# A change to a kernel

A Trainium2 kernel in raw Bass. Each change is traced through the code before it is run; then its result is given, and at the end why.

## The inputs

From the reference program:

~~~python
D_MODEL = 1024
BATCH = 1
SEQ = 512
DEPTH = 2
DEC_BATCH = 8
DEC_SEQ = 1
PAST_LEN = 256
PAGE_SIZE = 128
N_A = DEPTH // 2
N_B = DEPTH - N_A
HEAD_DIM = 64
N_HEADS = D_MODEL // (2 * HEAD_DIM)
QK_DIM = N_HEADS * 2 * HEAD_DIM
V_DIM = N_HEADS * 2 * HEAD_DIM
D_FF = ((8 * D_MODEL // 3 + 255) // 256) * 256
CONV_WIDTH = 31
ROPE_THETA = 10000.0
Q_BLOCK = 128
EPS = 1e-6
LAMBDA_STD = 0.1
kernel_name = "yoco_conformer_diffattn_step"
_drawn_inputs = setup_inputs
def setup_inputs(seed: int = 0) -> dict:
    key = jax.random.key(seed)
    ks = jax.random.split(key, 32)
    n_pages = PAST_LEN // PAGE_SIZE
    n_pool = (DEC_BATCH * n_pages * 5) // 4
    f32 = jnp.float32
    nrm = lambda k, shape, s: jax.random.normal(k, shape, f32) * s
    gain = lambda k, shape: 1.0 + 0.02 * jax.random.normal(k, shape, f32)
    page_table = jax.random.permutation(ks[5], n_pool)[:DEC_BATCH * n_pages]
    page_table = page_table.reshape(DEC_BATCH, n_pages).astype(jnp.int32)
    return {
        "x_prompt": nrm(ks[0], (BATCH, SEQ, D_MODEL), 1.0),
        "x_sample": nrm(ks[1], (DEC_BATCH, DEC_SEQ, D_MODEL), 1.0),
        "state_conv": nrm(ks[2], (N_A, DEC_BATCH, CONV_WIDTH - 1, D_MODEL), 0.5),
        "cache_k": nrm(ks[3], (n_pool, PAGE_SIZE, N_HEADS, 2 * HEAD_DIM), 1.0),
        "cache_v": nrm(ks[4], (n_pool, PAGE_SIZE, N_HEADS, 2 * HEAD_DIM), 1.0),
        "page_table": page_table,
        "norm_ffn": gain(ks[6], (DEPTH, 2, D_MODEL)),
        "ffn_w_in": nrm(ks[7], (DEPTH, 2, D_MODEL, 2 * D_FF), D_MODEL ** -0.5),
        "ffn_w_out": nrm(ks[8], (DEPTH, 2, D_FF, D_MODEL), D_FF ** -0.5),
        "norm_mix": gain(ks[9], (DEPTH, D_MODEL)),
        "conv_w_in": nrm(ks[10], (N_A, D_MODEL, 2 * D_MODEL), D_MODEL ** -0.5),
        "conv_b_in": nrm(ks[11], (N_A, 2 * D_MODEL), 0.02),
        "conv_dw": nrm(ks[12], (N_A, CONV_WIDTH, D_MODEL), CONV_WIDTH ** -0.5),
        "conv_dw_b": nrm(ks[13], (N_A, D_MODEL), 0.02),
        "conv_ln_g": gain(ks[14], (N_A, D_MODEL)),
        "conv_ln_b": nrm(ks[15], (N_A, D_MODEL), 0.02),
        "conv_w_out": nrm(ks[16], (N_A, D_MODEL, D_MODEL), D_MODEL ** -0.5),
        "conv_b_out": nrm(ks[17], (N_A, D_MODEL), 0.02),
        "kv_norm": gain(ks[18], (D_MODEL,)),
        "w_kv": nrm(ks[19], (D_MODEL, QK_DIM + V_DIM), D_MODEL ** -0.5),
        "w_q": nrm(ks[20], (N_B, D_MODEL, QK_DIM), D_MODEL ** -0.5),
        "lambda_q1": nrm(ks[21], (N_B, HEAD_DIM), LAMBDA_STD),
        "lambda_k1": nrm(ks[22], (N_B, HEAD_DIM), LAMBDA_STD),
        "lambda_q2": nrm(ks[23], (N_B, HEAD_DIM), LAMBDA_STD),
        "lambda_k2": nrm(ks[24], (N_B, HEAD_DIM), LAMBDA_STD),
        "subln_g": gain(ks[25], (N_B, 2 * HEAD_DIM)),
        "w_o": nrm(ks[26], (N_B, V_DIM, D_MODEL), V_DIM ** -0.5),
        "norm_final": gain(ks[27], (D_MODEL,)),
    }
def setup_inputs(seed=0):
    import zlib
    import numpy as np
    out = dict(_drawn_inputs(seed))
    spreads = {}
    factors = {'norm_ffn': 3.76,
     'norm_mix': 2.667,
     'conv_b_in': 2.754,
     'conv_ln_g': 3.259,
     'conv_ln_b': 2.867,
     'kv_norm': 2.906,
     'lambda_q1': 4.077,
     'lambda_k1': 6.874,
     'subln_g': 41.346,
     'norm_final': 9.702,
     'conv_b_out': 5.392}
    for name, (base, spread) in spreads.items():
        noise = np.random.default_rng([zlib.crc32(name.encode()), seed]).standard_normal(out[name].shape)
        drawn = base * np.exp(spread * noise) if base else spread * noise
        out[name] = __import__('jax').numpy.asarray(drawn.astype(out[name].dtype))
    for name, factor in factors.items():
        out[name] = (out[name] * factor).astype(out[name].dtype)
    return out
~~~

## The kernel

This version passes the check below. Parts that the changes do not touch are left out, as marked.

~~~python
import math
from contextlib import ExitStack
import numpy as np
import concourse.bass as bass
from concourse import mybir
from concourse.alu_op_type import AluOpType as ALU
F32 = mybir.dt.float32
F32R = mybir.dt.float32r
BF16 = mybir.dt.bfloat16
I32 = mybir.dt.int32
ACT = mybir.ActivationFunctionType
AX = mybir.AxisListType
P = 128
D = 1024
KD = D // P
SEQ = 512
NS = 8
T = SEQ + NS
HALF = T // 2
FF = 2816
KF = FF // P
HEADS = 8
HD = 64
CW = 31
PAST = 256
PAGE = 128
NPG = PAST // PAGE
# ... lines 28 to 32 left out
MIX = KF - KD
NEG = -1.0e30
# ... lines 35 to 41 left out
C_ID, C_ROT, C_MASK, C_PAIR, C_EVEN, C_ODD = 0, P, 2 * P, 3 * P, 3 * P + HD, 3 * P + HD + 1
NCST = C_ODD + 1
# ... lines 44 to 46 left out
    def __init__(self, kind, tiles, chunks, per, weights, j=0):
        self.kind, self.tiles, self.chunks, self.per, self.weights, self.j = kind, tiles, chunks, per, weights, j
# ... lines 49 to 67 left out
    for ph in phases:
        ph.chunk0, ph.unit0, ph.pair0, ph.h0 = chunk, unit, pairs, h
# ... lines 70 to 73 left out
        if ph.kind in ("up", "conv_in", "k", "q"):
# ... lines 75 to 81 left out
def trunk(nc, xT, vec_d, cst_d, rope_d, lam_d, stateT, state, cache_k, cache_v, pages, w_in, w_out, c_in, c_out,
          w_kv, w_q, w_o, y_d, conv_d, new_state_d, k_d, v_d, vs_d):
    q_dram = nc.dram_tensor("q_dram", (NS, D), F32, kind="Internal").ap()
    phases = plan(w_in, w_out, c_in, c_out, w_kv, w_q, w_o)
    KIND = {}
    for ph in phases:
        KIND.setdefault(ph.kind, []).append(ph)
    last_phase = phases[-1]
    with ExitStack() as ctx:
        def sb(name, shape, dt=F32):
            return ctx.enter_context(nc.sbuf_tensor(name, shape, dt))
        def sem(name):
            return ctx.enter_context(nc.semaphore(name))
# ... lines 95 to 103 left out
        where = {}
# ... lines 105 to 115 left out
        t_gate = place("t_gate", [P, 2, T])
# ... lines 117 to 119 left out
        cst = place("cst", [P, NCST])
# ... lines 121 to 133 left out
        mx_s = place("mx_s", [P, 4])
# ... lines 135 to 143 left out
        XG, HH, HL = where["xg_hi"][0], where["h_hi"][0], where["h_lo"][0]
        room = MIX * T * 4
        def over(base, size, items):
            made, at = [], base
            for name, shape in items:
                made.append(place(name, shape, at=at))
                at = where[name][1]
            assert at <= base + size, (items, at - base - size)
            return made
        lam_row, lam_prod = over(HH, room, [("lam_row", [1, 4, HD]), ("lam_prod", [1, 2, HD])])
        conv, made_0 = over(HL, room, [("conv", [P, KD, T]), ("made_0", [P, ACT_TAPS - 1, SEQ])])
        glu, conv_b, tail, diag, made_1 = over(HH, room, [
            ("glu", [P, 2, CW - 1 + T]), ("conv_b", [P, SEQ]), ("tail", [P, KD, CW - 1 + NS]), ("diag", [P, 2, PE_TAPS, P]),
            ("made_1", [P, ACT_TAPS, SEQ])])
        STATE_TILES = 4
        past, = over(HH + (KF - STATE_TILES) * T * 4, STATE_TILES * T * 4, [("past", [P, KD, CW - 1, NS])])
        weighed, = over(where["sq"][0], 2 * T * 4, [("weighed", [P, CW - 1, NS])])
# ... lines 161 to 169 stand in the diff
        tg0 = where["t_gate"][0]
        qb, kprod = over(tg0, 6 * T * 4, [("qb", [P, 2, D]), ("kprod", [P, D])])
        av, = over(tg0, 2 * D * 4, [("av", [P, SEQ])])
        own, dec_o, dec_sq, dec_n, z_dec = over(where["sq"][0], T * 4, [
            (n, [P, HD]) for n in ("own", "dec_o", "dec_sq", "dec_n")] + [("z_dec", [P, NS, HEADS, 2])])
        at_dec = [place("at_dec0", [P, NS * HD], at=where["acc"][0]), place("at_dec1", [P, NS * HD], at=where["sq"][0] + T * 4)]
        K_SLOTS = [page[:, i, :] for i in range(4)]
        V_FIRST = [page[:, i, :] for i in range(4, 8)] + [page_4[:, :]]
        V_ALL = K_SLOTS + V_FIRST
        BATCH = NS // 2
        ps_all = ctx.enter_context(nc.psum_tensor("ps_all", [P, 8, 512], F32))
        unit = [ps_all[:, 2 * s:2 * s + 2, 0:HALF] for s in range(2)]
        ps_stat = ps_all[:, 4:6, 0:HALF]
        ps_rot = ps_all[:, 6:8, 0:HALF]
# ... lines 184 to 189 left out
        drained = sem("drained")
# ... lines 191 to 214 left out
        rope_done = sem("rope_done")
# ... lines 216 to 229 left out
        in_kt, in_vt = sem("in_kt"), sem("in_vt")
        vec_in = sem("vec_in")
        x_in = [sem(f"x_in{i}") for i in range(4)]
# ... lines 233 to 238 stand in the diff
        max_done = sem("max_done")
        exp_done = sem("exp_done")
        a_done = sem("a_done")
# ... lines 242 to 246 left out
        o_lo_made = sem("o_lo_made")
        kprod_done = sem("kprod_done")
        kred_done = sem("kred_done")
        d_new, d_scores, d_max, d_exp, d_weights = (sem(n) for n in ("d_new", "d_scores", "d_max", "d_exp", "d_weights"))
        d_turned, d_turned_read, d_out, d_squared, d_stat, d_normed = (
            sem(n) for n in ("d_turned", "d_turned_read", "d_out", "d_squared", "d_stat", "d_normed"))
# ... lines 253 to 271 left out
        def groups(engine, ph, body, first=False, last=False):
# ... lines 273 to 308 left out
        LN_DIRECT = 5
        ln_sq = [t_out[:, 0, :], t_out[:, 1, :], t_act[:, 1, :]]
        Q0 = KIND["q"][0].unit0
# ... lines 312 to 321 stand in the diff
            return diag[:, (m + i // PE_TAPS) % 2 if isinstance(m, int) else m, i % PE_TAPS, :]
        def v_slot(i):
            n = BATCH * NPG
            if i < n:
                return len(K_SLOTS) + i % len(V_FIRST), (i - len(V_FIRST) if i >= len(V_FIRST) else None)
            slot = i - n
            if slot < len(K_SLOTS):
                return slot, None
            first = slot - len(K_SLOTS)
            return slot, first + len(V_FIRST) if first + len(V_FIRST) < n else first
# ... lines 332 to 336 left out
        def _(sp):
            def load_chunk(ph, g, c):
                n = ph.chunk0 + 4 * g + c
                if not (isinstance(n, int) and n < 4):
                    wait_then_address(sp, weights_ready, n - 3)
                dst = raw[:, c, 0:ph.tiles * P].rearrange("p (k c) -> p k c", c=P)
                sp.dma_start(dst, ph.weights(g, c)).then_inc(raw_full[c], 16)
# ... lines 344 to 346 left out
            def load_page(i):
                if i >= len(K_SLOTS):
                    sp.wait_ge(kprod_done, i - len(K_SLOTS) + 1)
                s = i % len(K_SLOTS)
                sp.dma_start(K_SLOTS[s], page_of(i, cache_k)).then_inc(k_page_full[s], 16)
            def load_q(b):
                if b >= 2:
                    sp.wait_ge(kprod_done, NPG * (b - 1))
                sp.dma_start(qb[:, b % 2, :], q_dram[b:b + 1, :].broadcast_to([P, D])).then_inc(qb_full[b % 2], 16)
            def load_v_page(i):
                slot, before = v_slot(i)
                if slot < len(K_SLOTS) and before is None:
                    sp.wait_ge(kprod_done, NS * NPG)
                if before is not None:
                    sp.wait_ge(v_page_used, before + 1)
                sp.dma_start(V_ALL[slot], page_of(i, cache_v)).then_inc(v_page_full[i], 16)
            first_chunk = phases[0]
            sp.dma_start(vec[:, :], vec_d).then_inc(vec_in, 16)
            for i in range(len(x_in)):
                k = slice(i * KD // len(x_in), (i + 1) * KD // len(x_in))
                if i < 2:
                    half = slice(i * KD // 2, (i + 1) * KD // 2)
                    dst = raw[:, 0, i * KD // 2 * P:(i + 1) * KD // 2 * P].rearrange("p (k c) -> p k c", c=P)
                    sp.dma_start(dst, first_chunk.weights(0, 0)[:, half, :]).then_inc(raw_full[0] if i else first_half, 16)
                sp.dma_start(x[:, k, :], xT[:, k, :]).then_inc(x_in[i], 16)
            load_chunk(first_chunk, 0, 1)
            sp.dma_start(cst[:, :], cst_d).then_inc(inputs, 16)
            sp.dma_start(lam_row[0:1, :, :], lam_d).then_inc(inputs, 16)
            sp.dma_start(pages_s[0:1, :], pages).then_inc(inputs, 16)
            load_chunk(first_chunk, 0, 2)
            load_chunk(first_chunk, 0, 3)
            sp.dma_start(past[:, :, :, :], stateT).then_inc(in_state, 16)
            for ph in phases:
                if ph.kind == "o":
                    for c in range(4):
                        load_chunk(ph, 0, c)
# ... lines 383 to 393 stand in the diff
                    for i in range(len(V_FIRST), NS * NPG):
                        load_v_page(i)
                    for c in range(4):
                        load_chunk(ph, 1, c)
                elif ph.kind == "conv_in":
# ... lines 399 to 401 left out
                else:
                    groups(sp, ph, lambda g: [load_chunk(ph, g, c) for c in range(4)
                                              if not (ph is first_chunk and isinstance(g, int))], first=ph is first_chunk)
            sp.wait_ge(kv_out, N_KV_OUT)
            sp.wait_ge(out_done, N_OUT)
        @block.tensor
        def _(pe):
            def chunk(ph, g, c, between=(), tiles=None, halves=(0, 1)):
# ... lines 410 to 419 left out
                if part == 0 and not (isinstance(u, int) and u < 2):
                    pe.wait_ge(drained, u - 1)
                opening = isinstance(g, int) and g == 0 and (c < ph.per or ph.kind == "conv_out" and c == 1) and ph.kind != "v"
                last_v = ph.kind == "v" and g == ph.groups - 1 and c == 3
                for k in tiles:
# ... lines 425 to 439 left out
                    for i, (w, m) in enumerate(((w_hi, hi), (w_hi, lo), (w_lo, hi))):
                        for s in halves:
                            mm = nc.tensor.matmul(unit[slot][:, s, :], w[:, c % 2, k * P:(k + 1) * P],
# ... lines 443 to 448 left out
            def mean(m, src, out):
                for s in range(2):
                    mm = nc.tensor.matmul(out[:, s, :], ones_d[:, :], src[:, s * HALF:(s + 1) * HALF],
                                          start=m == 0, stop=m == KD - 1)
                return mm
            def tap_products(m):
# ... lines 455 to 458 left out
                for i in range(n):
                    if i % PE_TAPS == 0:
                        pe.wait_ge(diag_made, PE_TAPS * m + min(i + PE_TAPS, n))
                    mm = nc.tensor.matmul(ps_all[:, 4 + m % 2, :], diagonal(m, i), glu[:, m % 2, v + i:v + i + SEQ],
# ... lines 463 to 469 left out
            def layer_norm(made):
                tap_products(KD - 1)
                for m in range(KD - 3, KD):
                    mm = conv_mean(m)
# ... lines 474 to 480 left out
            def variance(sums, free):
# ... lines 482 to 486 left out
                for s in range(2):
                    mm = nc.tensor.matmul(ps_stat[:, s, :], ones_d[:, :], acc[:, s * HALF:(s + 1) * HALF], start=True, stop=True)
# ... lines 489 to 495 left out
            def turn_v(m):
# ... lines 497 to 501 left out
                for t in range(SEQ // P):
                    mm = nc.tensor.transpose(ps_all[:, 6, t * P:(t + 1) * P], t_gate[:, m % 2, t * P:(t + 1) * P],
                                             cst[:, C_ID:C_ID + P])
                mm.then_inc(v_turned, 1)
            def scores(s):
# ... lines 507 to 514 left out
                for c in range(2):
                    rows = slice(c * HD, (c + 1) * HD)
                    nc.tensor.matmul(ps_all[:, 2 * (s % 2) + c, 0:keys], qT[rows, h, t * P:(t + 1) * P],
                                     kT[rows, h, 0:keys], start=True, stop=False)
                for c in range(2):
                    mm = nc.tensor.matmul(ps_all[:, 2 * (s % 2) + c, keys - P:keys], ident_b[:, :], mask_b[:, :],
                                          start=False, stop=True)
                mm.then_inc(scores_done, 1)
            def turn_a(s):
# ... lines 524 to 526 left out
                for k in range(s % (SEQ // P) + 1):
                    mm = nc.tensor.transpose(ps_all[:, 4, k * P:(k + 1) * P],
                                             at_n[:, s % 2, k * P:(k + 1) * P], cst[:, C_ID:C_ID + P])
                mm.then_inc(aT_done, 1)
            def values(s):
# ... lines 532 to 535 left out
                for k in range(t + 1):
                    mm = nc.tensor.matmul(ps_all[:, 6, t * P:(t + 1) * P], aT[:, s % 2, k * P:(k + 1) * P],
                                          vT[:, h, k * P:(k + 1) * P], start=k == 0, stop=k == t)
                mm.then_inc(o_done, 1)
            def turn_o(h):
                pe.wait_ge(o_normed, h + 1)
                if h:
                    pe.wait_ge(o_lo_made, h)
                for t in range(SEQ // P):
# ... lines 545 to 571 stand in the diff
                pe.wait_ge(d_turned_read, b // BATCH + 1)
                pe.wait_ge(v_page_full[i], 16)
                for c in range(2):
                    mm = nc.tensor.matmul(ps_all[c * HD:(c + 1) * HD, 5, :], at_dec[g][:, b * HD:(b + 1) * HD],
                                          V_ALL[v_slot(i)[0]][:, c * SEQ:(c + 1) * SEQ],
                                          start=i == 0, stop=i == NS * NPG - 1)
                mm.then_inc(v_page_used, 1)
            def attention():
# ... lines 580 to 586 stand in the diff
                        scores(s + 2)
                    if s < STEPS:
# ... lines 589 to 611 stand in the diff
                pe.wait_ge(d_av_copied, 1)
                for h in range(HEADS):
                    at_f, c = h % 4 * P, h // 4
                    rows = slice(c * HD, (c + 1) * HD)
                    mm = nc.tensor.matmul(ps_all[:, 4 + c, h % 4 * NS:(h % 4 + 1) * NS], av[rows, at_f:at_f + P],
                                          cst[rows, C_ID + c * HD + h:C_ID + (c + 1) * HD:HEADS], start=True, stop=True)
                mm.then_inc(d_av_turned, 1)
                turn_o(HEADS - 1)
# ... lines 620 to 631 left out
            for ph in phases:
                if fresh(ph):
                    sums += KD
                def ramp():
                    half = KD // 2
# ... lines 637 to 683 left out
        def _(act):
# ... lines 685 to 691 left out
            def ahead(ph, g, c):
                to = coming(ph, g, c)
                if to:
                    round_hi(*to)
# ... lines 696 to 708 left out
            half = KD // 2 * P
# ... lines 710 to 774 left out
            def conv_in(ph):
# ... lines 776 to 821 left out
                for m in range(KD):
                    act.wait_ge(ln_scaled, m + 1)
                    nc.scalar.activation(t_act[:, m % 2, :], t_gate[:, m % 2, :], ACT.Silu, scale=col("ln_g", m),
                                         bias=col("ln_b", m)).then_inc(ln_done, 1)
# ... lines 826 to 832 left out
            def rotary(ph):
                r0, u0 = (0, K0) if ph.kind == "k" else (KD, Q0)
# ... lines 835 to 872 left out
            def attention():
                def exps(s):
# ... lines 875 to 878 left out
                    for c in range(2):
                        e = nc.scalar.activation(pr[:, s % 2, c, 0:keys], ps_all[:, 2 * (s % 2) + c, 0:keys], ACT.Exp,
                                                 bias=nmx[:, s % 2, c:c + 1],
                                                 accum_out=lsum[:, s // 4 % 2, s % 4, c:c + 1])
                    e.then_inc(exp_done, 1)
                def copy_q():
                    act.wait_ge(q_turned, 1)
                    for i in range(2):
                        nc.scalar.activation(kprod[0:NS, i * SEQ:(i + 1) * SEQ], ps_all[0:NS, 5 + 2 * i, :], ACT.Copy
                                             ).then_inc(q_copied, 1)
                    act.wait_ge(q_copied, 2)
                    act.dma_start(q_dram, kprod[0:NS, :]).then_inc(q_stored, 16)
                def head_hi(h):
                    act.wait_ge(o_turned, h + 1)
# ... lines 893 to 903 stand in the diff
                    if s < STEPS:
                        keys = (s % 4 + 1) * P
                        act.wait_ge(aT_done, s + 1)
                        nc.scalar.activation(aT[:, s % 2, 0:keys], ps_all[:, 4, 0:keys], ACT.Copy
                                             ).then_inc(aT_copied, 1)
                    if s - 1 in SCORES_AT:
# ... lines 910 to 916 stand in the diff
                        act.wait_ge(o_done, s)
                        o_t = ps_all[:, 6, t * P:(t + 1) * P]
                        nc.scalar.activation(junk[:, :], o_t, ACT.Square, accum_out=ssq[:, h % 2, t:t + 1])
                        nc.scalar.activation(o_raw[h % 2][:, t, :], o_t, ACT.Copy).then_inc(o_taken, 1)
                act.wait_ge(d_out, 1)
                nc.scalar.activation(dec_sq[:, :], dec_o[:, :], ACT.Square).then_inc(d_squared, 1)
                head_hi(HEADS - 1)
                act.wait_ge(d_normed, 1)
                nc.scalar.activation(h_hi[:, MIX:KF, SEQ:T], dec_n[:, :].rearrange("p (h b) -> p h b", h=HEADS),
                                     ACT.Copy, scale=sub_g[:, 0:1]).then_inc(o_hi_made, 1)
# ... lines 927 to 946 left out
        def _(dve):
            links = [0]
            def link(instruction):
                links[0] += 1
                instruction.then_inc(dve_self, 1)
                dve.wait_ge(dve_self, links[0])
# ... lines 953 to 959 left out
            def ahead(ph, g, c):
                to = coming(ph, g, c)
                if to:
                    split_lo(*to)
# ... lines 964 to 986 left out
            half = KD // 2 * P
# ... lines 988 to 1099 left out
            def conv_in(ph):
# ... lines 1101 to 1142 left out
                for i in range(1, KD - LN_DIRECT):
# ... lines 1144 to 1146 left out
                    nc.vector.tensor_tensor(acc[:, :], acc[:, :] if i > 1 else ln_sq[0], ln_sq[i], ALU.add).then_inc(ln_summed, 1)
# ... lines 1148 to 1152 left out
                for m in range(KD):
                    nc.vector.tensor_tensor(t_gate[:, m % 2, :], conv[:, m, :], rstd[:, :], ALU.mult).then_inc(ln_scaled, 1)
# ... lines 1155 to 1157 left out
            def rotary(ph):
                r0 = 0 if ph.kind == "k" else KD
                cs = cs_k if ph.kind == "k" else cs_q
                def sine(r):
                    dve.wait_ge(swapped[r % 2], 64 * (r // 2 + 1))
                    nc.vector.tensor_tensor(t_out[:, r % 2, :], t_out[:, r % 2, :], cs[:, 1, :], ALU.mult).then_inc(sin_done, 1)
# ... lines 1164 to 1169 stand in the diff
                        if ph.kind == "q":
                            nc.vector.scalar_tensor_tensor(halves(t_gate[:, r % 2, :]), unit[c % 2], SCALE, halves(rstd[:, :]),
# ... lines 1172 to 1179 stand in the diff
                            sine(r - 1)
                if ph.kind == "k":
                    sine(r0 + KD - 1)
                else:
                    attention(ph, sine)
            def v(ph):
                for g in range(ph.groups):
                    for c in range(4):
# ... lines 1188 to 1192 left out
                        if m < 2:
                            dve.wait_ge(rope_done, KD - 1 + m)
# ... lines 1195 to 1197 left out
                        scaled(t_gate[:, m % 2, :], m % 2).then_inc(drained, 1)
# ... lines 1199 to 1203 left out
            def attention(ph, sine):
                def maxima(s):
                    keys = (s % 4 + 1) * P
                    dve.wait_ge(scores_done, s + 1)
                    nc.vector.tensor_reduce(nmx[:, s % 2, :], ps_all[:, 2 * (s % 2):2 * (s % 2) + 2, 0:keys], AX.X, ALU.max,
                                            negate=True).then_inc(max_done, 1)
                def combine(s):
                    e, keys = s % 2, (s % 4 + 1) * P
                    dve.wait_ge(exp_done, s + 1)
                    both = lsum[:, s // 4 % 2, s % 4, :]
# ... lines 1214 to 1217 left out
                    nc.vector.scalar_tensor_tensor(at_n[:, e, 0:keys], pr[:, e, 1, 0:keys], coef[:, e:e + 1], pr[:, e, 0, 0:keys],
                                                   ALU.mult, ALU.add).then_inc(a_done, 1)
                def own_scores():
                    dve.wait_ge(rope_done, 2 * KD)
                    nc.vector.memset(z_dec[:, :, :, :], 0.0).then_inc(d_new, 1)
                    dve.wait_ge(d_new, 1)
                    for c in range(2):
                        rows = slice(c * HD, (c + 1) * HD)
                        nc.vector.scalar_tensor_tensor(z_dec[rows, :, :, c].rearrange("p b h -> p h b"), qT[rows, :, SEQ:T], float(D),
                                                       kT[rows, :, SEQ:T], ALU.mult, ALU.mult).then_inc(d_new, 1)
# ... lines 1228 to 1234 stand in the diff
                    link(nc.vector.reciprocal(mx_s[rows, 3:4], mx_s[rows, 2:3]))
                    link(nc.vector.tensor_tensor(mx_s[rows, 0:1], mx_s[rows, 3:4], pairco[rows, :], ALU.mult))
                    nc.vector.tensor_scalar(p_dec[rows, :], p_dec[rows, :], mx_s[rows, 0:1], None, ALU.mult).then_inc(d_weights, 1)
                def take_weights(n):
                    mine = slice(n * BATCH, (n + 1) * BATCH)
                    dve.wait_ge(d_turned, n + 1)
                    dve.wait_ge(d_cleared, 2)
                    half, step = HD // 2, HD + HEADS
                    for g in range(NPG):
# ... lines 1244 to 1251 stand in the diff
                def multiply(i):
                    b, g = divmod(i, NPG)
                    dve.wait_ge(k_page_full[i % len(K_SLOTS)], 16 * (i // len(K_SLOTS) + 1))
                    if g == 0:
                        dve.wait_ge(qb_full[b % 2], 16 * (b // 2 + 1))
                    nc.vector.tensor_tensor(kprod[:, :], K_SLOTS[i % len(K_SLOTS)], qb[:, b % 2, :], ALU.mult
                                            ).then_inc(kprod_done, 1)
                def reduce(i):
                    b, g = divmod(i, NPG)
                    dve.wait_ge(kprod_done, i + 1)
                    nc.vector.tensor_reduce(s_dec[:, g, b, :], kprod[:, :].rearrange("p (j d) -> p j d", d=HD), AX.X,
                                            ALU.add).then_inc(kred_done, 1)
                def head_var(h):
                    l0 = lsum[:, h % 2, :, 0]
                    link(nc.vector.scalar_tensor_tensor(var[:, 0:SEQ // P], l0, EPS, l0, ALU.mult, ALU.mult))
                    dve.wait_ge(o_taken, SEQ // P * (h + 1))
                    nc.vector.scalar_tensor_tensor(var[:, 0:SEQ // P], ssq[:, h % 2, :], 1.0 / P, var[:, 0:SEQ // P],
                                                   ALU.mult, ALU.add).then_inc(o_var, 1)
                def head_lo(h):
                    dve.wait_ge(o_hi_made, h + 1)
# ... lines 1272 to 1279 stand in the diff
                    if s - 1 in SCORES_AT:
                        sample_maxima(SCORES_AT.index(s - 1))
                    if s in TURN_AT:
                        sample_weights(TURN_AT.index(s))
                    if 0 <= i < NS * NPG:
                        multiply(i)
                    if s + 2 < STEPS:
                        maxima(s + 2)
                    if 0 <= i < NS * NPG:
                        reduce(i)
                    h, t = divmod(s - 5, 4)
                    if t == 0 and h >= 0:
                        head_var(h)
# ... lines 1293 to 1299 stand in the diff
                    if s in TURN_AT:
                        take_weights(TURN_AT.index(s))
                dve.wait_ge(v_page_used, NS * NPG)
                nc.vector.tensor_copy(av[:, :], ps_all[:, 5, :]).then_inc(d_av_copied, 1)
                head_var(HEADS - 1)
                head_lo(HEADS - 2)
                dve.wait_ge(d_av_turned, 1)
                dve.wait_ge(d_turned_read, 2)
                nc.vector.tensor_tensor(halves(dec_o[:, :]), ps_all[:, 4:6, 0:HD // 2], halves(own[:, :]), ALU.add).then_inc(d_out, 1)
                head_lo(HEADS - 1)
                dve.wait_ge(d_stat, 1)
                nc.vector.tensor_scalar(var[0:HD, 0:1], ps_all[0:HD, 4, 0:1], D / P, EPS, ALU.mult, ALU.add).then_inc(d_inv, 1)
                dve.wait_ge(d_spread, 1)
                nc.vector.tensor_tensor(dec_n[:, :], ps_all[:, 4, 0:HD], dec_o[:, :], ALU.mult).then_inc(d_normed, 1)
                dve.wait_ge(o_hi_made, HEADS + 1)
                nc.vector.scalar_tensor_tensor(h_lo[:, MIX:KF, SEQ:T], dec_n[:, :].rearrange("p (h b) -> p h b", h=HEADS),
                                               sub_g[:, 0:1], h_hi[:, MIX:KF, SEQ:T], ALU.mult, ALU.subtract).then_inc(o_lo_made, 1)
# ... lines 1317 to 1336 left out
        def _(pool):
# ... lines 1338 to 1366 left out
            def add_products():
# ... lines 1368 to 1371 left out
                for m in range(KD):
# ... lines 1373 to 1380 left out
                    pool.dma_start(p[0], p[2], accum_op=ALU.add).then_inc(four_added, 16)
# ... lines 1382 to 1385 left out
                    pool.dma_start(p[4], p[6], accum_op=ALU.add).then_inc(three_added, 16)
                    pool.wait_ge(four_added, 16 * (m + 1))
                    pool.wait_ge(three_added, 16 * (m + 1))
                    pool.dma_start(p[0], p[4], accum_op=ALU.add).then_inc(seven_added, 16)
            def load_for(ph):
# ... lines 1391 to 1394 left out
                elif ph.kind == "q":
                    pool.dma_start(cs_q[:, :, :], rope_d).then_inc(in_rope[1], 16)
                    pool.wait_ge(kv_out, N_KV_OUT)
                    pool.dma_start(kT[:, :, :], k_d).then_inc(in_kt, 16)
            def rotary(ph):
                r0, u0 = (0, K0) if ph.kind == "k" else (KD, Q0)
                cs, out = (cs_k, k_new) if ph.kind == "k" else (cs_q, qT)
                def both(r):
                    pool.wait_ge(sin_done, r + 1)
                    pool.wait_ge(cos_done, r + 1)
                    nc.gpsimd.tensor_tensor(out[:, r - r0, :], t_act[:, r % 2, :], t_out[:, r % 2, :], ALU.add
# ... lines 1406 to 1414 stand in the diff
                        pool.dma_start(vT[:, :, t * P:(t + 1) * P], v_d[t * P:(t + 1) * P, :].rearrange("p (h f) -> p h f", f=P)
                                       ).then_inc(in_vt, 16)
                both(r0 + KD - 1)
            def attention():
                pool.wait_ge(chunk_used, KIND["o"][0].chunk0)
                for g in range(NPG):
                    nc.gpsimd.memset(at_dec[g][:, :], 0.0).then_inc(d_cleared, 1)
                def head_power(h):
# ... lines 1423 to 1425 left out
                    nc.gpsimd.tensor_tensor(o_raw[h % 2], o_raw[h % 2], inv[:, 0:SEQ // P].unsqueeze(2).broadcast_to([P, SEQ // P, P]),
                                            ALU.mult).then_inc(o_normed, 1)
# ... lines 1428 to 1430 left out
                power(1, HD).then_inc(d_inv, 1)
# ... lines 1432 to 1450 left out
def kernel(**inputs):
# ... lines 1452 to 1457 left out
    rows = np.concatenate([a[n].reshape(-1, P) for n in (
# ... lines 1459 to 1462 left out
    cst = np.concatenate([np.eye(P, dtype=f32), rot, np.where(i[None, :] > i[:, None], NEG, 0.0).astype(f32),
# ... lines 1464 to 1499 left out
~~~

## The check

Each version is built for the chip and then run in the instruction-level simulator with its race detector on. The run must end, and the outputs must be finite and agree with the reference within bounds. A version can fail by a data race, a semaphore race, a deadlock, NaN or inf, wrong values, a read of memory that it has not written, or a refusal by the build. The simulator fills memory that was never written with NaN and refuses most reads of bytes that still belong to an earlier tile.

## Change 1, to the kernel above

~~~diff
--- before.py
+++ after.py
@@ -161,9 +161,9 @@
         k_new, = over(HL, room, [("k_new", [P, KD, T])])
         cs_k, v_tok = over(HH, room, [("cs_k", [P, 2, T]), ("v_tok", [P, KD, SEQ])])
         qT, cs_q, pr = over(HL, room, [("qT", [P, KD, T]), ("cs_q", [P, 2, T]), ("pr", [P, 2, 2, SEQ])])
-        kT, at_n, aT, s_dec, p_dec, an_dec = over(HH, room, [
+        kT, at_n, aT, s_dec, p_dec, an_dec, q_last = over(HH, room, [
             ("kT", [P, KD, T]), ("at_n", [P, 2, SEQ]), ("aT", [P, 2, SEQ]), ("s_dec", [P, NPG, NS, 2 * HEADS]),
-            ("p_dec", [P, PAST + 1]), ("an_dec", [P, NS, HEADS])])
+            ("p_dec", [P, PAST + 1]), ("an_dec", [P, NS, HEADS]), ("q_last", [P, 3, NS])])
         page, = over(XG, 2 * KD * T * 4, [("page", [P, 8, D])])
         vT, = over(HH + room, KD * T * 4, [("vT", [P, KD, T])])
         page_4, = over(where["cs_q"][0], 2 * T * 4, [("page_4", [P, D])])
@@ -233,6 +233,7 @@
         k_page_full = [sem(f"k_page_full{s}") for s in range(4)]
         v_page_full = [sem(f"v_page_full{i}") for i in range(NS * NPG)]
         q_turned, q_copied, q_stored = sem("q_turned"), sem("q_copied"), sem("q_stored")
+        last_swapped, last_step, last_roped = sem("last_swapped"), sem("last_step"), sem("last_roped")
         qb_full = [sem(f"qb_full{s}") for s in range(2)]
         v_page_used = sem("v_page_used")
         scores_done = sem("scores_done")
@@ -312,10 +313,11 @@
         K0 = KIND["k"][0].unit0
         V0 = KIND["v"][0].unit0
         STEPS = HEADS * (SEQ // P)
-        K_FROM = 4
-        SCORES_AT = (K_FROM + BATCH * NPG, K_FROM + NS * NPG)
+        K_FROM = 2
+        SCORES_AT = (K_FROM + BATCH * NPG, 20)
         TURN_AT = tuple(s + 2 for s in SCORES_AT)
-        V_FROM = STEPS - NS * NPG
+        SAMPLE_BANK = (5, 7)
+        V_AT = tuple(range(13, 21)) + tuple(range(24, 32))
         def shares(m):
             return LAST_TAPS if isinstance(m, int) and m == KD - 1 else (DVE_TAPS, PE_TAPS, ACT_TAPS)
         def diagonal(m, i):
@@ -383,11 +385,9 @@
                     sp.wait_ge(chunk_used, ph.chunk0)
                     for i in range(NS * NPG):
                         load_page(i)
-                        if i == len(K_SLOTS) - 1:
+                        if i == 1:
                             sp.wait_ge(q_stored, 16)
-                            load_q(0)
-                            load_q(1)
-                        elif i >= len(K_SLOTS) and i % NPG == 1:
+                        if i % NPG == 1:
                             load_q(i // NPG)
                         if BATCH * NPG <= i < BATCH * NPG + len(V_FIRST):
                             load_v_page(i - BATCH * NPG)
@@ -545,27 +545,29 @@
                     mm = nc.tensor.transpose(ps_all[:, 7, t * P:(t + 1) * P], o_raw[h % 2][:, t, :], cst[:, C_ID:C_ID + P])
                 mm.then_inc(o_turned, 1)
             def turn_q():
-                pe.wait_ge(rope_done, 2 * KD)
+                pe.wait_ge(rope_done, 2 * KD - 1)
+                pe.wait_ge(last_roped, 1)
                 for h in range(HEADS):
-                    mm = nc.tensor.transpose(ps_all[0:NS, 5 + 2 * (h // 4), h % 4 * P:(h % 4 + 1) * P], qT[:, h, SEQ:T],
-                                             cst[:, C_ID:C_ID + P])
+                    mm = nc.tensor.transpose(ps_all[0:NS, 5 + 2 * (h // 4), h % 4 * P:(h % 4 + 1) * P],
+                                             qT[:, h, SEQ:T] if h < HEADS - 1 else q_last[:, 2, :], cst[:, C_ID:C_ID + P])
                 mm.then_inc(q_turned, 1)
             def sample_scores(n):
                 rows, mine = slice(n * HD, (n + 1) * HD), slice(n * BATCH, (n + 1) * BATCH)
-                pe.wait_ge(o_lo_made, (SCORES_AT[n] - 8) // 4 + 1)
+                if n:
+                    pe.wait_ge(o_lo_made, (SCORES_AT[n] - 8) // 4 + 1)
                 pe.wait_ge(kred_done, BATCH * NPG * (n + 1))
                 for g in range(NPG):
-                    nc.tensor.matmul(ps_all[rows, 7, g * P:(g + 1) * P], s_dec[:, g, mine].rearrange("p b j -> p (b j)"),
+                    nc.tensor.matmul(ps_all[rows, SAMPLE_BANK[n], g * P:(g + 1) * P], s_dec[:, g, mine].rearrange("p b j -> p (b j)"),
                                      cst[:, C_ID:C_ID + P], start=True, stop=True)
-                nc.tensor.matmul(ps_all[rows, 7, PAST:PAST + 1], z_dec[:, mine].rearrange("p b h c -> p (b h c)"),
+                nc.tensor.matmul(ps_all[rows, SAMPLE_BANK[n], PAST:PAST + 1], z_dec[:, mine].rearrange("p b h c -> p (b h c)"),
                                  ones_d[:, 0:1], start=True, stop=True).then_inc(d_scores, 1)
             def turn_samples(n):
                 rows, half = slice(n * HD, (n + 1) * HD), HD // 2
                 pe.wait_ge(d_weights, n + 1)
                 for g in range(NPG):
-                    nc.tensor.matmul(ps_all[:, 7, g * HD:g * HD + half], p_dec[rows, g * P:(g + 1) * P],
+                    nc.tensor.matmul(ps_all[:, SAMPLE_BANK[n], g * HD:g * HD + half], p_dec[rows, g * P:(g + 1) * P],
                                      cst[rows, C_PAIR + n * half:C_PAIR + (n + 1) * half], start=True, stop=True)
-                nc.tensor.matmul(ps_all[:, 7, 2 * HD:2 * HD + half], p_dec[rows, PAST:PAST + 1].broadcast_to([HD, P]),
+                nc.tensor.matmul(ps_all[:, SAMPLE_BANK[n], 2 * HD:2 * HD + half], p_dec[rows, PAST:PAST + 1].broadcast_to([HD, P]),
                                  cst[rows, C_PAIR + n * half:C_PAIR + (n + 1) * half], start=True, stop=True).then_inc(d_turned, 1)
             def sample_values(i):
                 b, g = divmod(i, NPG)
@@ -580,7 +582,11 @@
                 pe.wait_ge(in_kt, 16)
                 pe.wait_ge(mask_made, 2)
                 scores(0)
+                pe.wait_ge(drained, Q0 + KD)
+                nc.tensor.matmul(ps_all[:, 5, 0:NS], cst[:, C_ROT:C_ROT + P], t_gate[:, (KD - 1) % 2, SEQ:T], start=True, stop=True
+                                 ).then_inc(last_swapped, 1)
                 scores(1)
+                turn_q()
                 pe.wait_ge(in_vt, 16 * (SEQ // P))
                 for s in range(STEPS + 1):
                     if s + 2 < STEPS:
@@ -589,23 +595,20 @@
                         turn_a(s)
                     if s >= 1:
                         values(s - 1)
-                    if s == 1:
-                        turn_q()
                     h, t = divmod(s - 7, 4)
                     if t == 0 and 0 <= h < HEADS - 1:
                         if h == 0:
                             pe.wait_ge(q_copied, 2)
-                        for n in range(2):
-                            if TURN_AT[n] < s <= TURN_AT[n] + 4:
-                                pe.wait_ge(d_turned_read, n + 1)
+                        if TURN_AT[1] < s <= TURN_AT[1] + 4:
+                            pe.wait_ge(d_turned_read, 2)
                         turn_o(h)
                     if s in SCORES_AT:
                         pe.wait_ge(d_new, 3)
                         sample_scores(SCORES_AT.index(s))
                     if s in TURN_AT:
                         turn_samples(TURN_AT.index(s))
-                    if V_FROM <= s < STEPS:
-                        sample_values(s - V_FROM)
+                    if s in V_AT:
+                        sample_values(V_AT.index(s))
                 o = KIND["o"][0]
                 pe.wait_ge(exp_done, STEPS)
                 chunk(o, 0, 0, tiles=range(KD // 2), halves=(0,))
@@ -893,11 +896,10 @@
                     nc.scalar.activation(h_hi[:, MIX + h, 0:SEQ], ps_all[:, 7, :], ACT.Copy, scale=sub_g[:, 0:1]
                                          ).then_inc(o_hi_made, 1)
                 exps(0)
+                copy_q()
                 for s in range(STEPS + 1):
                     if s + 1 < STEPS:
                         exps(s + 1)
-                    if s == 2:
-                        copy_q()
                     h, t = divmod(s - 8, 4)
                     if t == 0 and 0 <= h < HEADS - 1:
                         head_hi(h)
@@ -910,7 +912,7 @@
                         n = SCORES_AT.index(s - 1)
                         rows = slice(n * HD, (n + 1) * HD)
                         act.wait_ge(d_max, n + 1)
-                        nc.scalar.activation(p_dec[rows, :], ps_all[rows, 7, 0:PAST + 1], ACT.Exp, bias=mx_s[rows, 1:2],
+                        nc.scalar.activation(p_dec[rows, :], ps_all[rows, SAMPLE_BANK[n], 0:PAST + 1], ACT.Exp, bias=mx_s[rows, 1:2],
                                              accum_out=mx_s[rows, 2:3]).then_inc(d_exp, 1)
                     if 1 <= s <= STEPS:
                         h, t = divmod(s - 1, 4)
@@ -1164,6 +1166,9 @@
                 for g in range(ph.groups):
                     for c in range(4):
                         r = r0 + 4 * g + c
+                        last_q = ph.kind == "q" and r == r0 + KD - 1
+                        if last_q:
+                            sine(r - 1)
                         dve.wait_ge(chunk_used, ph.chunk0 + 4 * g + c + 1)
                         if r >= 2:
                             dve.wait_ge(rope_done, r - 1)
@@ -1172,8 +1177,9 @@
                                                            ALU.mult, ALU.mult).then_inc(drained, 1)
                         else:
                             scaled(t_gate[:, r % 2, :], c % 2).then_inc(drained, 1)
-                        if not (ph.kind == "q" and r == r0 + KD - 1):
-                            ahead(ph, g, c)
+                        if last_q:
+                            continue
+                        ahead(ph, g, c)
                         if r == r0:
                             dve.wait_ge(in_rope[ph.kind == "q"], 16)
                         else:
@@ -1228,7 +1234,7 @@
                 def sample_maxima(n):
                     rows = slice(n * HD, (n + 1) * HD)
                     dve.wait_ge(d_scores, n + 1)
-                    nc.vector.tensor_reduce(mx_s[rows, 1:2], ps_all[rows, 7, 0:PAST + 1], AX.X, ALU.max, negate=True).then_inc(d_max, 1)
+                    nc.vector.tensor_reduce(mx_s[rows, 1:2], ps_all[rows, SAMPLE_BANK[n], 0:PAST + 1], AX.X, ALU.max, negate=True).then_inc(d_max, 1)
                 def sample_weights(n):
                     rows = slice(n * HD, (n + 1) * HD)
                     dve.wait_ge(d_exp, n + 1)
@@ -1244,8 +1250,8 @@
                         first = (n * BATCH * step - n * HD, n * HD)
                         to = at_dec[g][:, first[0]:first[0] + BATCH * step].rearrange("p (b c) -> p b c", c=step)
                         nc.vector.tensor_copy(to[:, :, first[1]:first[1] + HEADS],
-                                              ps_all[:, 7, g * HD:g * HD + half].rearrange("p (b h) -> p b h", b=BATCH))
-                    link(nc.vector.tensor_copy(an_dec[:, mine, :], ps_all[:, 7, 2 * HD:2 * HD + half].rearrange("p (b h) -> p b h", b=BATCH)))
+                                              ps_all[:, SAMPLE_BANK[n], g * HD:g * HD + half].rearrange("p (b h) -> p b h", b=BATCH))
+                    link(nc.vector.tensor_copy(an_dec[:, mine, :], ps_all[:, SAMPLE_BANK[n], 2 * HD:2 * HD + half].rearrange("p (b h) -> p b h", b=BATCH)))
                     nc.vector.tensor_tensor(own[:, :].rearrange("p (h b) -> p h b", h=HEADS)[:, :, mine],
                                             an_dec[:, mine, :].rearrange("p b h -> p h b"), v_s[:, :, mine], ALU.mult
                                             ).then_inc(d_turned_read, 1)
@@ -1272,8 +1278,13 @@
                     nc.vector.scalar_tensor_tensor(h_lo[:, MIX + h, 0:SEQ], ps_all[:, 7, :], sub_g[:, 0:1], h_hi[:, MIX + h, 0:SEQ],
                                                    ALU.mult, ALU.subtract).then_inc(o_lo_made, 1)
                 maxima(0)
+                late = t_gate[:, (KD - 1) % 2, SEQ:T]
+                nc.vector.tensor_tensor(q_last[:, 0, :], late, cs_q[:, 0, SEQ:T], ALU.mult).then_inc(last_step, 1)
+                dve.wait_ge(last_swapped, 1)
+                nc.vector.tensor_tensor(q_last[:, 1, :], ps_all[:, 5, 0:NS], cs_q[:, 1, SEQ:T], ALU.mult).then_inc(last_step, 1)
+                dve.wait_ge(last_step, 2)
+                nc.vector.tensor_tensor(q_last[:, 2, :], q_last[:, 0, :], q_last[:, 1, :], ALU.add).then_inc(last_roped, 1)
                 maxima(1)
-                sine(2 * KD - 1)
                 for s in range(STEPS):
                     i = s - K_FROM
                     combine(s)
@@ -1293,7 +1304,9 @@
                     h, t = divmod(s - 8, 4)
                     if t == 0 and h >= 0:
                         head_lo(h)
-                    if s == 0:
+                    if s == 1:
+                        sine(2 * KD - 1)
+                    if s == STEPS - 4:
                         ahead(ph, ph.groups - 1, 3)
                     if s == 3:
                         own_scores()
@@ -1406,9 +1419,12 @@
                                             ).then_inc(rope_done, 1)
                 pool.wait_ge(in_rope[ph.kind == "q"], 16)
                 for r in range(r0, r0 + KD):
+                    last_q = ph.kind == "q" and r == r0 + KD - 1
+                    if last_q:
+                        both(r - 1)
                     pool.wait_ge(drained, u0 + r - r0 + 1)
                     nc.gpsimd.tensor_tensor(t_act[:, r % 2, :], t_gate[:, r % 2, :], cs[:, 0, :], ALU.mult).then_inc(cos_done, 1)
-                    if r > r0:
+                    if r > r0 and not last_q:
                         both(r - 1)
                     t = r - r0 - 2
                     if ph.kind == "q" and 0 <= t < SEQ // P:
~~~

### Trace

1. The diff, in order.
   - Layout: `q_last` [P,3,NS] joins the list over `HH`.
   - Semaphores: `last_swapped`, `last_step`, `last_roped` are added.
   - Constants: `K_FROM` goes 4 to 2, `SCORES_AT` becomes (10, 20), `TURN_AT` (12, 22), `SAMPLE_BANK` (5, 7), and `V_AT` is 13..20 with 24..31.
   - SP: `load_q(0)` follows page 1 and `load_q(1)` follows page 3.
   - PE: `turn_q` moves ahead of the step loop and waits for `rope_done` 15 and `last_roped` 1. A small rotation product goes to bank 5. Sample scores use banks 5 and 7.
   - ACT: `copy_q` runs straight after `exps(0)`.
   - DVE: `sine(14)` moves before the last drain, `sine(15)` moves to s = 1, the last `ahead` moves to s = 28, and three small operations fill `q_last`.
   - Pool: `both(14)` precedes the cosine product of r = 15.

2. Space of the `HH` list. `room` = 14·520·4 = 29120 bytes. kT 16640 + at_n 4096 + aT 4096 + s_dec 1024 + p_dec 1028 + an_dec 256 + q_last 96 = 27236. It fits.

3. Who writes `q_last` before `turn_q` reads it? DVE writes row 0 and row 1, each incrementing `last_step`, waits for 2, then writes row 2 and increments `last_roped`. PE waits `last_roped` ≥ 1. Row 1 has one PSUM input and one SBUF input, which is legal for VectorE. Bank 5 is written by PE, read by DVE after `last_swapped`, and rewritten by `turn_q` only after `last_roped`. That handoff is ordered.

4. Does the opening deadlock? DVE drains r = 15 after `sine(14)` and `rope_done` 14, which Pool's `both(13)` supplies in iteration 14. `both(14)` waits `sin_done` 15 and `cos_done` 15, both already issued. PE's small product waits `drained` = Q0+8, which DVE has issued. `scores(0)` precedes `maxima(0)`, `last_swapped` precedes the second product, and `last_roped` precedes `turn_q`. ACT's `copy_q` waits `q_turned`, then `exps(1)` follows. DVE's `combine(0)` needs only `exps(0)`. No cycle shows in these lines.

5. Sample scores of batch half 0 at s = 10: `kred_done` 8 comes from `reduce(7)` at DVE step 9. Bank 5 was last read by `copy_q`, and PE waited `q_copied` 2 at s = 7. `sample_values(0)` at s = 13 waits `d_turned_read` 1, so it starts its bank 5 accumulation after `take_weights(0)` has read that bank. Half 1 at s = 20 uses bank 7: the wait is `o_lo_made` ≥ (20−8)//4+1 = 4, from `head_lo(3)` at DVE step 20, whose `turn_o(3)` was at PE step 19. `turn_o(4)` at 23 waits `d_turned_read` 2. `V_AT[8]` = 24 waits for the same half. These close.

6. Overlays next. `qb, kprod = over(tg0, 6 * T * 4, ...)`: from the base of `t_gate`, `qb` takes bytes 0..8191 and `kprod` 8192..12287. `t_gate` [P,2,T] takes 0..4159, its slot 1 being 2080..4159. The first copy, `qb[:, 0]`, is 0..4095, so it lies over both `t_gate` slots. The layout lines after `t_gate` are left out, so what else lies under `kprod` is inferred only from the 6·T·4 span, the size of three such pairs.

7. Who still reads `t_gate[:, 1, :]` for r = 15, and must it finish before `load_q(0)`? Pool issues `tensor_tensor(t_act[:, 1, :], t_gate[:, 1, :], cs[:, 0, :], ALU.mult).then_inc(cos_done, 1)`, waiting only for `drained`. `load_q(0)` writes all 128 partitions after `sp.wait_ge(q_stored, 16)`. The chain behind `q_stored` is `copy_q`, `q_turned`, `rope_done` ≥ 15 and `last_roped`.

8. Does `rope_done` 15 cover that Pool read? The increments come from `both(0)`..`both(14)` for 15 of them. In the new loop at r = 15, `both(14)` runs first, then the wait on `drained`, then the cosine product. The fifteenth increment therefore precedes the cosine read, and says nothing about it. `last_roped` comes from PE and DVE, reading only columns 512..519 on their own. `cos_done` 16 is waited on only inside `both(15)`, whose increment is `rope_done` 16. The old `turn_q` waited for `2 * KD` = 16, which covered `both(15)` and with it the cosine product. That cover is gone.

9. Could another printed wait order it? SP waits `chunk_used` up to `ph.chunk0`, a PE matter, and pages 0 and 1 need no `kprod_done`. PE before `turn_q` waits `in_kt` and `mask_made`; `in_kt` belongs to a DMA issued in `load_for`. Hidden waits in `scores` and `exps` cannot be read, but nothing in the printed part waits for `cos_done` 16 or `rope_done` 16 before `load_q(0)`. The DMA write of bytes 2080..4095 and the Pool read of the same bytes are unordered.

10. A second collision of the same origin: `multiply(0)` now runs at s = 0 + `K_FROM` = 2 and writes `kprod[:, :]`. `dve.wait_ge(rope_done, 2 * KD)` sits in `own_scores`, called at s = 3. With `K_FROM` = 4 that wait preceded every multiply; now the first multiply precedes it. The third buffer pair of the span starts at 8320, its slot 1 at 10400, within `kprod`. If it is `t_out` or `t_act`, `both(15)` reads it for `rope_done` 16 while `multiply(0)` may overwrite it.

11. `copy_q` has the same trouble sooner: it writes `kprod[0:NS, ...]`, partitions 0..7, after `q_turned`, whereas `sine(15)` is issued by DVE only at s = 1, and `both(15)` after that. `combine(0)` needs only `exps(0)`, so nothing printed holds `copy_q` until `both(15)` has read its inputs. Under the inferred layout either rotary operand of r = 15 on partitions 0..7 can be destroyed, which would also damage `qT` of the last head.

12. Does engine timing rescue it? The engines are independent and meet only through semaphores, by the Trainium skill's "Trainium Architecture — The Big Picture", which calls unsynchronised concurrent access to one memory a real hazard. A long path through `q_stored` is no order, and a race detector tests order.

13. Weighing. Banks, counts and deadlock close where traced. The missing order between Pool's cosine read of `t_gate[:, 1]` and `load_q(0)` rests on printed addresses; the `kprod` collisions reinforce it. Wrong values could follow from the same overwrites, but the unordered accesses should be reported first. The forecast is a data race.

Verdict before the run: it fails with a data race (chance of passing: 7 in 100).

### Result

The version failed with a data race.

~~~text
RaceCondition: Single-core race (core 0)
READ(t_gate_60) without proper synchronization with prior op WRITE(t_gate_60) which is DVE instruction #758, but this READ is only synchronized with DVE instructions through #756.
Prior Instruction I-12622 : DVE TensorScalarPtr wait:S[rope_done]>=14 out=[dt.float32@t_gate_60_set+520:[[1040, 128], [1, 520]]] in=[dt.float32@ps_all_set+1024:[[4096, 128], [512, 2], [1, 260]], 0.125, dt.float32@rstd_57_set:[[520, 128], [1, 520]]] op0=AluOpType.mult reverse0=False op1=AluOpType.mult reverse1=False apply_transpose=False is_tensor_scalar_addr=False is_scalar_tensor_tensor=True is_tensor_tensor_scan=False negate_second_output=False  update:S[drained]++1
Current Instruction I-12625 : DVE TensorTensor out=[dt.float32@q_last_108_set:[[24, 128], [1, 8]]] in=[dt.float32@t_gate_60_set+1032:[[1040, 128], [1, 8]], dt.float32@cs_q_100_set+512:[[1040, 128], [1, 8]]] op=AluOpType.mult  update:S[last_step]++1
~~~

## Trying a fix

DVE #758 is the r = 15 drain into `t_gate` slot 1, which waits `rope_done` 14. The current read is `q_last[:, 0, :]`, covered only through DVE #756: its `late` line has no `drained` wait. Queue order does not make a same-engine read-after-write safe; the Trainium skill's VectorE page says so. Change 1 added that read. A DVE wait for Q0+KD supplies the order; PE's equal wait comes too late for row 0.

Steps 8 to 11 found the same early use beside it. SP needs `rope_done` 16 before `load_q(0)`, which then also covers `multiply(0)`. `copy_q` cannot wait for 16: `sine(15)` follows `combine(1)`, which needs the later `exps(1)`. Its staging therefore goes to page slot 4, free until V page 0.

~~~diff
--- before.py
+++ after.py
@@ -388,4 +388,5 @@
                         if i == 1:
                             sp.wait_ge(q_stored, 16)
+                            sp.wait_ge(rope_done, 2 * KD)
                         if i % NPG == 1:
                             load_q(i // NPG)
@@ -888,8 +889,8 @@
                     act.wait_ge(q_turned, 1)
                     for i in range(2):
-                        nc.scalar.activation(kprod[0:NS, i * SEQ:(i + 1) * SEQ], ps_all[0:NS, 5 + 2 * i, :], ACT.Copy
+                        nc.scalar.activation(page[0:NS, 4, i * SEQ:(i + 1) * SEQ], ps_all[0:NS, 5 + 2 * i, :], ACT.Copy
                                              ).then_inc(q_copied, 1)
                     act.wait_ge(q_copied, 2)
-                    act.dma_start(q_dram, kprod[0:NS, :]).then_inc(q_stored, 16)
+                    act.dma_start(q_dram, page[0:NS, 4, :]).then_inc(q_stored, 16)
                 def head_hi(h):
                     act.wait_ge(o_turned, h + 1)
@@ -1280,4 +1281,5 @@
                 maxima(0)
                 late = t_gate[:, (KD - 1) % 2, SEQ:T]
+                dve.wait_ge(drained, Q0 + KD)
                 nc.vector.tensor_tensor(q_last[:, 0, :], late, cs_q[:, 0, SEQ:T], ALU.mult).then_inc(last_step, 1)
                 dve.wait_ge(last_swapped, 1)
~~~

The DVE wait counts the r = 15 drain, so the reported read is ordered. SP's wait closes the `t_gate` overwrite without a cycle, since `sine(15)` at s = 1 needs no `qb`. Page slot 4 is reached after DVE saw all q chunks used, through `drained`, PE and `q_turned`; V page 0 follows `q_stored`. The left-out rotary and layout lines, and the sign of `C_ROT`, remain the risk. A pass is likelier than not. Chance of passing: 73 in 100.

The patched version passed the check.

The run confirms the patch as a whole, which cures the reported fault; nothing was run on a chip. No run tested the SP wait or the move of `copy_q` alone, and the move rests on a layout that is left out. SP gives up an overlap, since pages 2 and 3 now also wait for `both(15)`. Reading `late` after `dve.wait_ge(last_swapped, 1)` would order that read too.

## Why change 1 failed

In the check, VectorE's queue order does not cover its own write; a read needs a wait or an explicit drain that is ordered after that write. Before the change this spot held only `maxima(0)`, `maxima(1)` and `sine(2 * KD - 1)`.

On a chip, the Trainium skill's VectorE page says the DRAIN does not make such a read safe, but measured that one intervening DVE op removes the stale data. `maxima(0)` stands between, so harm from this pair is unlikely (not run).

The trace in hindsight. The forecast was right, but by a different cause than the one reported. Steps 7 to 9 decided it, on Pool's cosine read of `t_gate` slot 1 against `load_q(0)`; the message names two DVE instructions. Step 3 is where the pair should have appeared: it followed the writes of `q_last` and the bank 5 handoff, and left out the `late` input of row 0. Steps 6, 10 and 11 rested partly on an inferred layout.

The results settle none of those other collisions, since no run had them without the reported one. The patched version orders or avoids them: SP waits `rope_done` 2·KD = 16 before `load_q(0)`, which holds `multiply(0)` too through `qb_full`, and `copy_q` stages in `page` slot 4 instead of `kprod`.

To carry over. When a change adds a VectorE read of a tile that VectorE itself wrote, look on the same queue for a wait on the semaphore of that write or of a later VectorE compute instruction, or for an explicit drain; waits by Pool or PE on it do not serve by themselves, unless VectorE then waits on something that they issue afterwards.
